# A change to a kernel

A Trainium2 kernel in raw Bass. Each change is traced through the code before it is run; then its result is given, and at the end why.

## The inputs

From the reference program:

~~~python
D_MODEL = 1024
BATCH = 1
SEQ = 512
DEPTH = 1
N_MIXERS = 2
N_META = 16
FOX_HEADS = 16
FOX_HEAD_DIM = D_MODEL // FOX_HEADS
FOX_Q_BLOCK = 128
HGRN_EXPAND = 128
HGRN_HEADS = D_MODEL // HGRN_EXPAND
HGRN_DK = HGRN_EXPAND
HGRN_DV = D_MODEL // HGRN_HEADS
HGRN_CHUNK = 64
FFN_HIDDEN = -(-8 * D_MODEL // (3 * 256)) * 256
N_FOX = (DEPTH + N_MIXERS - 1) // N_MIXERS
N_HGRN = DEPTH // N_MIXERS
EPS = 1e-6
GLA_HEADS = 4
GLA_DK = D_MODEL // 2 // GLA_HEADS
GLA_DV = D_MODEL // GLA_HEADS
GLA_GATE_RANK = 16
GLA_GATE_TAU = 16.0
GLA_CHUNK = 64
GLA_IN = 2 * GLA_HEADS * GLA_DK + GLA_HEADS * GLA_DV + GLA_GATE_RANK + GLA_HEADS * GLA_DV
MLA_HEADS = 8
MLA_NOPE = 128
MLA_ROPE = 64
MLA_V = D_MODEL // MLA_HEADS
MLA_Q_LORA = D_MODEL // 4
MLA_KV_LORA = D_MODEL // 8
MLA_IN = MLA_Q_LORA + MLA_KV_LORA + MLA_ROPE
MLA_SCALE = (MLA_NOPE + MLA_ROPE) ** -0.5
ROPE_THETA = 10000.0
Q_BLOCK = 128
MOE_GROUPS = 8
MOE_PER_GROUP = 8
MOE_EXPERTS = MOE_GROUPS * MOE_PER_GROUP
def setup_inputs(seed=0):
    out = dict(first_inputs(seed))
    for name, value in second_inputs(seed + 1).items():
        if name != "x":
            out[name + "_2"] = value
    return out
def setup_inputs(seed=0):
    import zlib
    import numpy as np
    out = dict(_drawn_inputs(seed))
    spreads = {}
    factors = {'attn_norm': 3.454, 'fox_q_norm': 5.936, 'fox_k_norm': 4.235, 'ffn_norm': 4.125}
    for name, (base, spread) in spreads.items():
        noise = np.random.default_rng([zlib.crc32(name.encode()), seed]).standard_normal(out[name].shape)
        drawn = base * np.exp(spread * noise) if base else spread * noise
        out[name] = __import__('jax').numpy.asarray(drawn.astype(out[name].dtype))
    for name, factor in factors.items():
        out[name] = (out[name] * factor).astype(out[name].dtype)
    return out
~~~

## The kernel

This version passes the check below. Parts that the changes do not touch are left out, as marked.

~~~python
from contextlib import ExitStack
import concourse.bass as bass
from concourse import mybir
F32 = mybir.dt.float32
F32R = mybir.dt.float32r
I32 = mybir.dt.int32
U32 = mybir.dt.uint32
ALU = mybir.AluOpType
ACT = mybir.ActivationFunctionType
AX = mybir.AxisListType.X
P = 128
EPS = 1e-6
NEG = -1e30
W_SLOTS = 2
CK_SLOTS = 4
# ... lines 16 to 18 left out
class Count:
    def __init__(self, eng, sem):
        self.eng, self.sem, self.n = eng, sem, 0
# ... lines 22 to 24 left out
    def wait(self):
        self.eng.wait_ge(self.sem, self.n)
    def link(self, ins):
        self.inc(ins)
        self.wait()
def wait(eng, sem, value):
    if not isinstance(value, int) or value > 0:
        eng.wait_ge(sem, value)
def program(nc, x, meta_tokens, attn_norm, ffn_norm, final_norm, fox_w_in, fox_b_f, fox_q_norm, fox_k_norm,
            fox_w_out, ffn_w_in, ffn_w_out, attn_norm_2, ffn_norm_2, final_norm_2, gla_w_in, gla_w_gate,
            gla_b_gate, gla_out_norm, gla_w_o, moe_w_group, moe_w_expert, moe_w1, moe_w3, moe_w2, out):
    _, SEQ, D = x.shape
    META = meta_tokens.shape[0]
    T = SEQ // P
    KD = D // P
    HEADS = fox_b_f.shape[1]
    HD = D // HEADS
# ... lines 42 to 49 left out
    CH = 64
# ... lines 51 to 65 left out
    with ExitStack() as ctx:
# ... lines 67 to 71 left out
        def bank(b, n=1):
            return ps[:, b * 512:(b + n) * 512]
# ... lines 74 to 78 left out
        xres_t = sb("xres", T * D)
        hT_t, hTr = with_halves("hT", KD * SEQ, 0, KD * SEQ)
        xn_t = sb("xn", T * D)
# ... lines 82 to 86 left out
        qgain = sb("qgain", 1)
        kgain = sb("kgain", 1)
        bf = sb("bf", HEADS)
# ... lines 90 to 92 left out
        tri = sb("tri", P)
        strict = sb("strict", P)
        ones = sb("ones", P)
        amask = sb("amask", P)
        gmask = sb("gmask", P)
        ss = sb("ss", 8)
        rstd = sb("rstd", 8)
        ssq = sb("ssq", 9 * HEADS)
        rsq = sb("rsq", 9 * HEADS)
        zf = sb("zf", 5 * HEADS)
        zt = sb("zt", 5 * HEADS)
        cc = sb("cc", 5 * HEADS)
        ncc = sb("ncc", 5 * HEADS)
# ... lines 106 to 113 left out
        xres = xres_t[:, :].rearrange("p (t d) -> p t d", t=T)
        hT = wring[:, W_SLOTS * 4096:].rearrange("p (k s) -> p k s", k=KD)
        hTh = [hTr[:, k * SEQ:(k + 1) * SEQ] for k in range(KD)]
        xn = xn_t[:, :].rearrange("p (t d) -> p t d", t=T)
# ... lines 118 to 133 left out
        scr = [arena[:, 4096:5120], arena[:, 5120:6144]]
# ... lines 135 to 139 left out
        hTl_first = [bigr[:, (k // 2) * 4 * D + 3 * D + (k % 2) * SEQ:(k // 2) * 4 * D + 3 * D + (k % 2 + 1) * SEQ] for k in range(KD)]
# ... lines 141 to 167 left out
        s_ms = sem("mean_square_ready")
        s_pw = sem("root_taken")
        s_dve = sem("dve_self")
        s_act = sem("act_self")
        s_ss = sem("squares_summed")
        s_xn = sem("normed")
# ... lines 174 to 176 left out
        s_mB = sem("proj_done")
        s_eA = sem("proj_out_act")
        s_eD = sem("proj_out_dve")
# ... lines 180 to 183 left out
        s_sqh = sem("head_squares")
        s_rs = sem("head_rstd")
        s_lf = sem("forget_log")
        s_cps = sem("decay_sums")
        s_c = sem("decay_ready")
# ... lines 189 to 199 left out
        s_res = sem("residual_added")
# ... lines 201 to 203 left out
        s_x2 = sem("x2_ready")
# ... lines 205 to 261 left out
        def add_tile(name, cols, parts, release=None, ends=None):
            w = len(tiles)
            slot = w % W_SLOTS
            k = max(a + n for a, n, _, _ in parts)
            view = wring[:, slot * 4096:slot * 4096 + k * cols].rearrange("p (k n) -> p k n", k=k)
            slot_count[slot] += 16 * len(parts)
            if release is None:
                chunk_at[name] = len(chunks)
                for c in range(k if cols == 512 else 1):
                    chunks.append((name, c) if cols == 512 else (name, None))
                    if ends is None or c < k - 1 and cols == 512:
                        n_ck[0] += 1
                        released.append((s_ck, n_ck[0]))
                    else:
                        released.append(ends)
                release = (s_lo, len(chunks))
            tiles.append((slot, [(view[:, a:a + n, c:c + s.shape[2]], s) for a, n, c, s in parts], release))
            tile_at[name], tile_ready[name] = view, (s_w[slot], slot_count[slot])
        unitsB = []
        for name, c0, n in (("k", D, 2), ("q", 0, 2), ("f", 4 * D, 1), ("v", 2 * D, 2), ("g", 3 * D, 2)):
# ... lines 282 to 288 stand in the diff
                cols = HEADS if name == "f" else 512
                parts = [(0, KD, 0, W0[:, :, c0 + j * 512:c0 + j * 512 + cols])]
                if name == "g":
                    add_tile(f"{name}{j}", cols, parts, release=(s_mg, T * (j + 1)))
                else:
                    add_tile(f"{name}{j}", cols, parts, ends=(s_mB, len(unitsB)))
        attn_end = len(chunks)
# ... lines 296 to 298 left out
        n_ck[0] -= CK_SLOTS - 1
# ... lines 300 to 315 left out
        n_ck[0] -= CK_SLOTS - 1
        unitsG = []
        for name, c0, n in (("a", 2 * QK + D, 1), ("q", 0, 1), ("k", QK, 1), ("v", 2 * QK, 2), ("r", 2 * QK + D + RANK, 2)):
            for j in range(n):
                if name == "a":
                    unitsG.append((name, 0, 0, "D"))
                elif name != "r":
                    for t in range(T):
                        unitsG.append((name, j, t, {"q": "A", "k": "D", "v": "D"}[name]))
# ... lines 325 to 333 left out
        for j in range(2):
            add_tile(f"gwo{j}", 512, [(0, KD, 0, WGO[:, :, j * 512:(j + 1) * 512])],
                     ends=(s_mO, n_out + 4 * (j + 1)))
# ... lines 337 to 342 stand in the diff
        def chunk_views(c):
            name, k = chunks[c]
            src = tile_at[name] if k is None else tile_at[name][:, k, :]
            o = (c % CK_SLOTS) * 1024
# ... lines 347 to 352 left out
        def high_half(act, c):
            name, k = chunks[c]
            src, hi, _ = chunk_views(c)
            if c == chunk_at[name]:
                act.wait_ge(*tile_ready[name])
            if c >= CK_SLOTS:
                act.wait_ge(*released[c - CK_SLOTS])
            if c == attn_end:
# ... lines 361 to 364 left out
        def low_half(pool, c):
            src, hi, lo = chunk_views(c)
            pool.wait_ge(s_hi, c + 1)
            pool.tensor_tensor(lo, src, hi, ALU.subtract).then_inc(s_lo, 1)
# ... lines 369 to 375 left out
        def evacs(units, u):
            return sum(v[3] == units[u][3] for v in units[:u + 1])
# ... lines 378 to 433 left out
        def _(sp):
            for t in range(T):
                sp.dma_start(xres[:, t, :], x[0, t * P:(t + 1) * P, :]).then_inc(s_x[t], 16)
# ... lines 437 to 463 left out
            for t in range(T):
                sp.wait_ge(s_fin, t + 1)
                sp.dma_start(out[0, t * P:(t + 1) * P, :], xres[:, t, :]).then_inc(s_out, 16)
            sp.wait_ge(s_out, 16 * T)
        @block.scalar
        def _(act):
# ... lines 470 to 485 left out
            act.dma_start(gainrow[:, :], final_norm.rearrange("(a n) -> a n", a=1).to_broadcast([P, D])).then_inc(s_row, 16)
            squared = [0]
            def squares(n, t, src, rows=P):
                n = squared[0]
                squared[0] += 1
                wait(act, s_ss, n - 1)
                act.activation(scr[n % 2][0:rows, :], src, ACT.Square, accum_out=ss[0:rows, t:t + 1]).then_inc(s_ss, 1)
# ... lines 493 to 505 left out
            squares(0, T, metax, META)
            high_halves(0, CK_SLOTS, lambda c: None)
            act.wait_ge(s_small, 16 * len(small))
            tp_out(0, gcols[:, 0:KD])
            def headsq(n, src, rows=P):
                if n >= 2:
                    act.wait_ge(s_rs, n - 1)
                act.activation(scr[n % 2][0:rows, :], src, ACT.Square).then_inc(s_sqh, 1)
            def proj_out(tile):
                for u, (name, j, t, eng) in enumerate(unitsB):
                    if eng == "A" and (name, j) == tile:
                        act.wait_ge(s_mB, u + 1)
                        o = {"q": 0, "k": D, "v": 2 * D}[name] + j * 512
                        if t == T:
                            act.copy(mkv[0:META, o - D:o - D + 512], bank(u % 8)[0:META, :]).then_inc(s_eA, 1)
                        else:
                            act.copy(qkvg[:, t, o:o + 512], bank(u % 8)).then_inc(s_eA, 1)
            q_end = chunk_at["f0"] - 1
            def before_chunk(c):
                for tile in (("k", 0), ("k", 1), ("q", 0), ("q", 1), ("v", 0)):
# ... lines 526 to 544 stand in the diff
                if h >= 2 and i == 0:
                    act.wait_ge(s_S, T * (h - 1))
                dst, gain, n = ((QT[h % 2][0:HA, :], qgain, SEQ), (KT[h % 2][0:HA, META:META + SEQ], kgain, SEQ),
                                (KT[h % 2][0:HA, 0:META], kgain, META))[i]
                act.activation(dst, bank(QB)[0:HA, 0:n], ACT.Copy, scale=gain[0:HA, :]).then_inc(s_qkA, 1)
            def exps(s):
# ... lines 551 to 555 left out
                act.activation(Pb[s % 3][:, 0:n], sbank(s, 0, n), ACT.Exp,
                               bias=mxn[:, 64 + s:65 + s], accum_out=rsum[:, s:s + 1]).then_inc(s_exp, 1)
# ... lines 558 to 564 left out
            act.wait_ge(s_rs, 9)
            act.wait_ge(s_c, 1)
# ... lines 567 to 578 left out
            high_halves(attn_end, attn_end + CK_SLOTS, lambda c: None)
            tp_out(1, None)
            def norm(n, done):
                for t in range(T):
                    act.wait_ge(*done(t))
                    squares(n, t, xres[:, t, :])
            high_halves(attn_end + CK_SLOTS, wo_end, lambda c: None)
            norm(2, lambda t: (s_res, 5 + t))
            high_halves(wo_end, wo_end + CK_SLOTS, lambda c: None)
            tp_out(2, gcols[:, KD:2 * KD])
            def silus(c):
                for j in range(FT // 2):
                    if chunk_at[f"in{j}"] + KD - 1 + CK_SLOTS == c:
                        for f in (2 * j, 2 * j + 1):
                            act.wait_ge(s_mH, f + 1)
                            if f >= 2:
# ... lines 595 to 604 stand in the diff
                for u, (name, j, t, eng) in enumerate(unitsG):
                    if name == kind:
                        act.wait_ge(s_mG, u + 1)
                        if name == "q":
                            act.activation(qT[:, t, :], bank(u % 8), ACT.Copy, scale=float(GK) ** -0.5).then_inc(s_gA, 1)
                        else:
                            act.activation(gz[:, t, :], bank(u % 8), ACT.Identity, bias=bgate[:, t:t + 1]).then_inc(s_gA, 1)
            def factors(h):
                act.wait_ge(s_gdv, 3 * h + 1)
                act.activation(tmp1, tmp1, ACT.Exp).then_inc(s_gac, 1)
                act.wait_ge(s_gac, 7 * h + 1)
                act.activation(tmp1, tmp1, ACT.Ln, bias=1.0).then_inc(s_gac, 1)
# ... lines 617 to 619 left out
                act.activation(Ex[0], D1, ACT.Exp, scale=1 / TAU).then_inc(s_gac, 1)
                act.activation(Ex[1], D1, ACT.Exp, scale=-1 / TAU).then_inc(s_gac, 1)
                act.activation(Ex[2], gg[:, h, :], ACT.Exp, scale=1 / TAU).then_inc(s_gac, 1)
                act.activation(Ex[3], D2, ACT.Exp, scale=1 / TAU).then_inc(s_gac, 1)
                act.activation(decay[:, h * NCH:(h + 1) * NCH].rearrange("p (c a) -> p c a", a=1),
                               gg[:, h, :].rearrange("p (c s) -> p c s", c=NCH)[:, :, CH - 1:CH],
                               ACT.Exp, scale=1 / TAU).then_inc(s_gac, 1)
# ... lines 627 to 637 left out
            for t in range(T):
# ... lines 639 to 641 left out
                for h in range(GH):
                    act.wait_ge(s_in, (2 * t + 2) * GH)
                    n = t * GH + h
                    wait(act, s_gss, n - 1)
# ... lines 646 to 650 left out
            for t in range(T):
                act.wait_ge(s_res, 29 + t)
# ... lines 653 to 658 left out
            act.activation(xw[:, T:2 * T], xw[:, T:2 * T], ACT.Exp).then_inc(s_rte, 1)
            def xT_out(b, j):
                act.wait_ge(s_mx1, b + 1)
                wait(act, s_gu, b - 1)
                act.copy(xeT[j % 2].rearrange("p k c -> p (k c)"), bank(j % 2)[:, 0:KD * C]).then_inc(s_mxA, 1)
            def silu(b, j):
                act.wait_ge(s_gu, b + 1)
                wait(act, s_mhid, b - 1)
# ... lines 667 to 696 left out
            for t in range(T):
                act.wait_ge(s_x2, T + t + 1)
                squares(6, t, xres[:, t, :])
        @block.tensor
        def _(pe):
            def transposes(n, ready, added=0):
                if added:
                    pe.wait_ge(s_res, added)
# ... lines 705 to 724 left out
            pe.wait_ge(s_xn, T + 1)
# ... lines 726 to 729 left out
            def free(units, u, sA, sD):
                if u >= 8:
                    v = u - 8
                    pe.wait_ge(sA if units[v][3] == "A" else sD, evacs(units, v))
            def project(units, first, name, j, n, hTl, moving, sA, sD, done):
                mine = [u for u, v in enumerate(units) if v[:2] == (name, j)]
                tile = ("g" if n else "") + f"{name}{j}"
                for k in range(KD):
# ... lines 738 to 740 left out
                    for u in mine:
                        t = units[u][2]
                        if k == 0:
                            free(units, u, sA, sD)
# ... lines 745 to 747 left out
                            last = three(bank(u % 8)[0:P if t < T else META, :], x, w, k == 0, k == KD - 1)
                        else:
                            last = three(bank(u % 8), cut(w, t * P, (t + 1) * P), (hTh[k], hTl[k]), k == 0, k == KD - 1)
                        if k == KD - 1:
# ... lines 752 to 758 stand in the diff
                u = [v[0] for v in unitsB].index("f")
                w = chunk("f0", None)
                free(unitsB, u, s_eA, s_eD)
                for t in range(T + 1):
                    for k in range(KD):
                        x = (hTh[k][:, t * P:(t + 1) * P], hTl_first[k][:, t * P:(t + 1) * P]) if t < T else (hTm_h[:, k, :], hTm_l[:, k, :])
                        last = three(bank(u % 8)[0:P if t < T else META, t * HEADS:(t + 1) * HEADS], x,
                                     tuple(v[:, k, :] for v in w), k == 0, k == KD - 1)
                last.then_inc(s_mB, 1)
            def banks_free(units, sA, sD):
# ... lines 769 to 786 stand in the diff
                    pe.wait_ge(s_stage, h + 1)
                wait(pe, s_qkA, 3 * h + i)
                if i == 2:
                    last = pe.transpose(bank(QB)[0:HA, 0:META], kam[h % 2][0:META, :], ident[0:META, 0:META])
# ... lines 791 to 815 left out
            def pv(s):
                h, i = divmod(s, T)
                pe.wait_ge(s_ptA, s + 1)
                wait(pe, s_o, s)
# ... lines 820 to 825 left out
            def gate_step(s):
# ... lines 827 to 831 left out
                if k == 0:
                    wait(pe, s_eg, g)
# ... lines 834 to 882 left out
            for f0, f1 in halves:
                for i in range(f0 // 2, f1 // 2):
                    for k in range(KD):
# ... lines 886 to 888 left out
                        if k == 0:
                            if i == 1:
                                pe.wait_ge(s_tpD, 3 * KD + 1)
                            elif 2 * i - f0 < 4 and f0:
                                pe.wait_ge(s_res, 8 + (2 * i - f0) * 2 + 4)
# ... lines 894 to 934 left out
            for c in range(NCH):
                t, r = divmod(c, 2)
                rows = slice(r * CH, (r + 1) * CH)
                for h in range(GH):
                    if c < NCH - 1:
                        if c >= 1:
                            pe.wait_ge(s_S2, (c - 1) * GH + (h | 1) + 1)
                        pe.matmul(ubank(h, c), kst[rows, h, t, :],
                                  gv[rows, t, h * GV:(h + 1) * GV], start=True, stop=True).then_inc(s_U, 1)
# ... lines 944 to 954 left out
                    for n in (2 * (c * GH + h), 2 * (c * GH + h) + 1):
# ... lines 956 to 959 left out
                        if k == 0:
                            wait(pe, s_er, u - 1)
# ... lines 962 to 997 left out
            def A(b, j, n):
                pe.wait_ge(s_xe[j % 4], n)
                wait(pe, s_mxA, b - 1)
                tokens(j, j % 4)
            def gate_up(j, slot):
                w13, _ = eslot(slot)
# ... lines 1004 to 1009 left out
            def B(b, j, n_w):
                pe.wait_ge(s_ew[j], n_w)
                pe.wait_ge(s_mxA, b + 1)
                wait(pe, s_mhid, b - 1)
# ... lines 1014 to 1020 left out
            def Ct(b, j):
                pe.wait_ge(s_mhid, b + 1)
                wait(pe, s_mhTe, b)
# ... lines 1024 to 1031 left out
            def Dy(b, j):
                pe.wait_ge(s_mhTe, b + 1)
                wait(pe, s_myA, b - 1)
                wait(pe, s_myD, b - 1)
# ... lines 1036 to 1067 left out
        def _(dve):
            me = Count(dve, s_dve)
            roots = Count(dve, s_ms)
            def rms_scale(dst, src, n):
                roots.inc(dve.tensor_scalar(dst, src, 1.0 / n, EPS, ALU.mult, ALU.add))
                dve.wait_ge(s_pw, roots.n)
            def tp_out(n, gain):
                for k in range(KD):
                    dve.wait_ge(s_tpA, KD * n + k + 1)
                    lo = (hTl_later if n else hTl_first)[k]
                    if gain is not None:
                        dve.scalar_tensor_tensor(out=lo, in0=bank(k), scalar=gain[:, k:k + 1], in1=hTh[k], op0=ALU.mult,
# ... lines 1080 to 1094 stand in the diff
            dve.wait_ge(s_small, 16 * 9)
            tp_out(0, gcols[:, 0:KD])
            dve.wait_ge(s_tp, KD + 1)
            me.link(dve.tensor_tensor(hTm, bank(0)[:, 0:KD * META].rearrange("p (k s) -> p k s", k=KD),
                                      gcols[:, 0:KD].unsqueeze(2).to_broadcast([P, KD, META]), ALU.mult))
            me.link(dve.tensor_copy(hTm_h, hTm))
# ... lines 1101 to 1141 stand in the diff
                i = s % T
                n = META + P * (i + 1)
                dve.wait_ge(s_S, s + 1)
                me.link(dve.tensor_tensor(sbank(s, n - P, n), sbank(s, n - P, n), amask[:, :], ALU.add))
                me.link(dve.tensor_reduce(mxn[:, s:s + 1], sbank(s, 0, n), AX, ALU.max))
                dve.tensor_scalar(mxn[:, 64 + s:65 + s], mxn[:, s:s + 1], -1.0, None, ALU.mult).then_inc(s_mx, 1)
            def attn_out(s):
                h, i = divmod(s, T)
                me.link(dve.reciprocal(rinv[:, s:s + 1], rsum[:, s:s + 1]))
                dve.wait_ge(s_pv, s + 1)
                dve.tensor_scalar(xn[:, i, h * HD:(h + 1) * HD], bank(OB)[:, 0:HD], rinv[:, s:s + 1], None, ALU.mult).then_inc(s_o, 1)
            def gate_out(g):
# ... lines 1154 to 1167 stand in the diff
            gate_out(2 * T - 1)
            dve.wait_ge(s_o, NS)
            for t in range(T):
                dve.wait_ge(s_sig, t + 1)
                dve.tensor_tensor(xn[:, t, :], xn[:, t, :], qkvg[:, t, 3 * D:], ALU.mult).then_inc(s_og, 1)
            tp_out(1, None)
            def residual(base, norm, swap=0):
                for j in range(2):
                    for t in range(T):
                        dve.wait_ge(s_mO, base + j * T + t + 1)
                        d = xres[:, t, j * 512:(j + 1) * 512]
                        dve.tensor_tensor(d, d, bank(4 * (j ^ swap) + t), ALU.add).then_inc(s_res, 1)
                        if j and t and norm:
                            norm(t - 1)
                if norm:
                    norm(T - 1)
            def norm_tile(n_ss, n_res):
                def norm(t):
                    dve.wait_ge(s_res, n_res + T + t + 1)
                    dve.wait_ge(s_ss, n_ss + t + 1)
                    rms_scale(rstd[:, t:t + 1], ss[:, t:t + 1], D)
                    dve.tensor_scalar(xn[:, t, :], xres[:, t, :], rstd[:, t:t + 1], None, ALU.mult).then_inc(s_xn, 1)
                return norm
            residual(0, norm_tile(5, 0))
            tp_out(2, gcols[:, KD:2 * KD])
            def hidden_values(f0, f1):
                for f in range(f0, f1):
                    dve.wait_ge(s_silu, f + 1)
                    wait(dve, s_act, f - 1)
                    dve.tensor_tensor(prod[f % 2], sg[f % 2], bank((2 * f + 1) % 8), ALU.mult).then_inc(s_hid, 1)
                    dve.wait_ge(s_hid, f + 1)
                    me.link(dve.tensor_copy(act_h[f - f0], prod[f % 2]))
                    dve.tensor_tensor(act_l[f - f0], prod[f % 2], act_h[f - f0], ALU.subtract).then_inc(s_act, 1)
# ... lines 1201 to 1215 stand in the diff
                    if (name, j) != (kind, jj):
                        continue
                    dve.wait_ge(s_mG, u + 1)
                    b = bank(u % 8)
                    if name == "a":
                        dve.tensor_copy(alrT[0:RANK, :], b[0:RANK, :]).then_inc(s_gD, 1)
                    elif name == "k":
# ... lines 1223 to 1225 left out
            def logs(h):
# ... lines 1227 to 1230 left out
                me.link(dve.scalar_tensor_tensor(out=gz[:, h, :], in0=gz[:, h, :], scalar=0.0, in1=tmp1, op0=ALU.min, op1=ALU.subtract))
                me.link(dve.tensor_tensor_scan(gg[:, h, :], reset[:, :], gz[:, h, :], 0.0, ALU.mult, ALU.add))
                g3 = gg[:, h, :].rearrange("p (c s) -> p c s", c=NCH)
                dve.tensor_tensor(D1.rearrange("p (c s) -> p c s", c=NCH), g3, g3[:, :, CH // 2:CH // 2 + 1].to_broadcast([P, NCH, CH]),
                                  ALU.subtract).then_inc(s_gdv, 1)
                dve.tensor_tensor(D2.rearrange("p (c s) -> p c s", c=NCH), g3[:, :, CH - 1:CH].to_broadcast([P, NCH, CH]), g3,
                                  ALU.subtract).then_inc(s_gdv, 1)
            gla_proj_out("a", 0)
            zl = max(u for u, v in enumerate(unitsG) if v[0] == "z")
            dve.wait_ge(s_gA, evacs(unitsG, zl))
# ... lines 1241 to 1250 left out
            for h in range(GH):
                dve.wait_ge(s_gU, 2 * h + 2)
                dve.tensor_tensor(atm[:, h, :, :], bank(4 + h).rearrange("p (t s) -> p t s", t=T),
                                  gmask[:, :].unsqueeze(1).to_broadcast([P, T, P]), ALU.mult).then_inc(s_atm, 1)
# ... lines 1255 to 1263 left out
            for c in range(NCH):
                if c < NCH - 1:
                    for h in range(GH):
# ... lines 1267 to 1273 left out
                        else:
                            dve.scalar_tensor_tensor(out=St[:, h, (c + 1) % 2, :], in0=St[:, h, c % 2, :],
                                                     scalar=decay[:, h * NCH + c:h * NCH + c + 1], in1=u,
                                                     op0=ALU.mult, op1=ALU.add).then_inc(s_S2, 1)
# ... lines 1278 to 1281 left out
            def moe_input(t):
                dve.wait_ge(s_row2, 16)
                dve.wait_ge(s_res, 24 + T + t + 1)
                dve.wait_ge(s_ss, 17 + t + 1)
# ... lines 1286 to 1301 left out
            me.wait()
            for t in range(T):
                me.inc(dve.max_index(gi_u[:, t * 8:t * 8 + 8], gm8[:, t, :], lg[:, t, 0:GROUPS]))
            me.wait()
# ... lines 1306 to 1312 left out
            me.wait()
# ... lines 1314 to 1316 left out
            me.wait()
            dve.tensor_tensor(xw[:, T:2 * T], em8[:, :, 1], em8[:, :, 0], ALU.subtract).then_inc(s_oh, 1)
# ... lines 1319 to 1321 left out
            dve.tensor_tensor(ohs, oh[0], oh[1], ALU.add).then_inc(s_oh, 1)
# ... lines 1323 to 1334 left out
            me.wait()
# ... lines 1336 to 1347 left out
            me.wait()
# ... lines 1349 to 1369 left out
            me.wait()
            dve.memset(ovf[0:1, 0:1], 0.0).then_inc(s_tabs, 1)
            def hid(b, j):
                dve.wait_ge(s_msl, b + 1)
                wait(dve, s_mhT, b - 1)
# ... lines 1375 to 1385 left out
            def hT_out(b, j):
                dve.wait_ge(s_mhT, b + 1)
                wait(dve, s_my, b - 1)
# ... lines 1389 to 1412 left out
            for t in range(T):
# ... lines 1414 to 1416 left out
                dve.scalar_tensor_tensor(out=xres[:, t, :], in0=yv[:, 1, t, :], scalar=gates[:, T + t:T + t + 1], in1=xres[:, t, :],
                                         op0=ALU.mult, op1=ALU.add).then_inc(s_x2, 1)
            for t in range(T):
                dve.wait_ge(s_x2, T + t + 1)
                dve.wait_ge(s_ss, 21 + t + 1)
# ... lines 1422 to 1425 left out
        def _(pool):
# ... lines 1427 to 1434 left out
            me.wait()
# ... lines 1436 to 1438 left out
            me.inc(pool.affine_select(out=tri[:, :], in_=tri[:, :], compare_op=ALU.is_ge, fill=0.0, base=0,
# ... lines 1440 to 1446 left out
            me.wait()
            me.inc(pool.memset(gmask[0:CH, CH:P], 0.0))
            me.wait()
            pool.memset(ss[:, 7:8], 0.0).then_inc(s_cst, 1)
            rooted = Count(pool, s_pw)
            def root(v):
                pool.wait_ge(s_ms, rooted.n + 1)
                rooted.inc(pool.tensor_tensor(v, v, half[0:v.shape[0], 0:v.shape[1]], ALU.pow))
            def row_roots():
                for t in range(T):
                    root(rstd[:, t:t + 1])
            row_roots()
            root(rstd[0:META, T:T + 1])
# ... lines 1460 to 1466 stand in the diff
                me.inc(pool.memset(qa[b][:, :, HD:HD + 1], 1.0))
                me.inc(pool.memset(ka[b][:, :, HD + 1:HA], 1.0))
# ... lines 1469 to 1474 stand in the diff
            c3 = cc[:, 0:T * H].rearrange("p (t h) -> p t h", t=T)
            n3 = ncc[:, 0:T * H].rearrange("p (t h) -> p t h", t=T)
            for h in range(H):
# ... lines 1478 to 1480 left out
                pool.tensor_tensor(qa[b][:, :, 0:HD], qkvg[:, :, h * HD:(h + 1) * HD],
                                   rq[:, :, h:h + 1].to_broadcast([P, T, HD]), ALU.mult)
                pool.tensor_copy(qa[b][:, :, HD + 1:HA], c3[:, :, h:h + 1])
                pool.tensor_tensor(ka[b][:, :, 0:HD], qkvg[:, :, D + h * HD:D + (h + 1) * HD],
                                   rk_[:, :, h:h + 1].to_broadcast([P, T, HD]), ALU.mult)
                pool.tensor_copy(ka[b][:, :, HD:HD + 1], n3[:, :, h:h + 1])
                pool.tensor_tensor(kam[b][0:META, 0:HD], mkv[0:META, h * HD:(h + 1) * HD],
                                   rsq[0:META, 8 * H + h:8 * H + h + 1].to_broadcast([META, HD]), ALU.mult)
                pool.tensor_copy(kam[b][0:META, HD:HD + 1], ncc[0:META, T * H + h:T * H + h + 1]).then_inc(s_stage, 1)
# ... lines 1490 to 1497 stand in the diff
            pool.wait_ge(s_tp, KD * 4 + 1)
            me.link(pool.memset(reset[:, :], 1.0))
            pool.memset(reset[:, :].rearrange("p (c s) -> p c s", c=NCH)[:, :, 0:1], 0.0).then_inc(s_reset, 1)
            kl = max(u for u, v in enumerate(unitsG) if v[0] == "k")
            ends = [ffn_end + c for c in F_POOL] + [gla_end]
            for h in range(GH):
                low_halves(ends[h - 1] if h else ffn_end + CK_SLOTS, ends[h])
                if h == 0:
                    pool.wait_ge(s_gD, evacs(unitsG, kl))
# ... lines 1507 to 1509 left out
                me.wait()
                pool.tensor_tensor(qT[:, h, :], qT[:, h, :], Ex[0], ALU.mult)
                pool.tensor_tensor(kT[:, h, :], kT[:, h, :], Ex[1], ALU.mult).then_inc(s_gpl, 1)
            for t in range(T):
                pool.wait_ge(s_er, 2 * t + 2)
                v = gr[:, t, :].rearrange("p (h n) -> p h n", h=GH)
                pool.tensor_tensor(v, v, outn[:, :].unsqueeze(1).to_broadcast([P, GH, GV]), ALU.mult).then_inc(s_gr, 1)
                root(ssg[:, 32 + t * GH:32 + (t + 1) * GH])
            low_halves(gla_end, len(chunks))
            row_roots()
            for t in range(T):
                pool.wait_ge(s_hnrow, t + 1)
                pool.dma_start(hn_dram[t * P:(t + 1) * P, :], xn[:, t, :]).then_inc(s_hnd, 16)
            pool.dma_start(gainrow[:, :], final_norm_2.rearrange("(a n) -> a n", a=1).to_broadcast([P, D])).then_inc(s_row2, 16)
# ... lines 1524 to 1532 left out
            pool.tensor_scalar(ovc, ovc, 0.5, None, ALU.add).then_inc(s_cst, 1)
# ... lines 1534 to 1541 left out
            def gather(b, j, n):
                j = j % 4
                wait(pool, s_mx1, b - 3)
# ... lines 1545 to 1608 left out
def kernel(**inputs):
# ... lines 1610 to 1615 left out
    for name in _INS:
        a = _np.ascontiguousarray(inputs[name])
        arrays[f"in_{name}_dram"] = a
        args.append(nc.dram_tensor(f"in_{name}_dram", a.shape, _mybir.dt.from_np(a.dtype), kind="ExternalInput").ap())
    args.append(nc.dram_tensor("out_0_dram", inputs["x"].shape, _mybir.dt.float32, kind="ExternalOutput").ap())
# ... lines 1621 to 1623 left out
~~~

## The check

Each version is built for the chip and then run in the instruction-level simulator with its race detector on. The run must end, and the outputs must be finite and agree with the reference within bounds. A version can fail by a data race, a semaphore race, a deadlock, NaN or inf, wrong values, a read of memory that it has not written, or a refusal by the build. The simulator fills memory that was never written with NaN and refuses most reads of bytes that still belong to an earlier tile.

## Change 1, to the kernel above

~~~diff
--- before.py
+++ after.py
@@ -282,7 +282,9 @@
             for j in range(n):
                 if name == "f":
                     unitsB.append((name, j, 0, "D"))
-                else:
+                elif name == "v" and j == 1:
+                    unitsB.append(("c", 0, 0, "D"))
+                if name != "f":
                     for t in range(T + (name in "kv")):
                         if name != "g":
                             unitsB.append((name, j, t, "AD"[t % 2]))
@@ -337,6 +339,7 @@
         NR = GROUPS + EXPERTS
         add_tile("rt", NR, [(0, KD, 0, moe_w_group[0].rearrange("(k p) n -> p k n", p=P)),
                             (0, KD, GROUPS, moe_w_expert[0].rearrange("(k p) n -> p k n", p=P))], release=(s_rt, 1))
+        NORMS = [(0, 0)] + [v for t in range(1, T) for v in ((0, t), (1, t - 1))] + [(1, T - 1)]
         def last_together(end):
             for c in range(end - CK_SLOTS, end):
                 released[c] = released[end - 1]
@@ -526,19 +529,21 @@
                     if chunk_at[f"{tile[0]}{tile[1]}"] + KD - 1 + CK_SLOTS == c:
                         proj_out(tile)
                 n = c - (q_end + CK_SLOTS + 1)
+                if n == 1:
+                    act.wait_ge(s_lf, 1)
+                    act.activation(zt[:, :], zt[:, :], ACT.Exp).then_inc(s_lf, 1)
+                    act.wait_ge(s_lf, 2)
+                    act.activation(zt[:, :], zt[:, :], ACT.Ln, bias=1.0).then_inc(s_lf, 1)
                 if n == 0:
                     act.wait_ge(s_eA, sum(v[3] == "A" and v[0] in "qk" for v in unitsB))
                     act.wait_ge(s_eD, sum(v[3] == "D" and v[0] in "qk" for v in unitsB))
+                n = c - (q_end + CK_SLOTS + 4)
                 if 0 <= n < 2 * T:
                     headsq(n, qkvg[:, n % T, n // T * D:(n // T + 1) * D])
                 elif n == 2 * T:
                     headsq(n, mkv[0:META, 0:D], META)
             high_halves(CK_SLOTS, attn_end, before_chunk)
             proj_out(("v", 1))
-            act.wait_ge(s_lf, 1)
-            act.activation(zt[:, :], zt[:, :], ACT.Exp).then_inc(s_lf, 1)
-            act.wait_ge(s_lf, 2)
-            act.activation(zt[:, :], zt[:, :], ACT.Ln, bias=1.0).then_inc(s_lf, 1)
             NS = HEADS * T
             def qk_out(h, i):
                 act.wait_ge(s_qkt, 3 * h + i + 1)
@@ -595,10 +600,12 @@
                                 act.wait_ge(s_hid, f - 1)
                             act.activation(sg[f % 2], bank((2 * f) % 8), ACT.Silu).then_inc(s_silu, 1)
             high_halves(wo_end + CK_SLOTS, ffn_end, silus)
-            norm(3, lambda t: (s_res, 21 + t))
-            for t in range(T):
-                act.wait_ge(s_x2, t + 1)
-                squares(4, t, xres[:, t, :])
+            for second, t in NORMS:
+                if second:
+                    act.wait_ge(s_x2, t + 1)
+                else:
+                    act.wait_ge(s_res, 21 + t)
+                squares(3 + second, t, xres[:, t, :])
             high_halves(ffn_end, ffn_end + CK_SLOTS, lambda c: None)
             tp_out(3, gcols[:, 2 * KD:3 * KD])
             def gla_proj_out(kind):
@@ -752,7 +759,24 @@
                             last.then_inc(done, 1)
                     if k < KD - 1:
                         last.then_inc(s_ck, 1)
-            for name, j in (("k", 0), ("k", 1), ("q", 0), ("q", 1), ("f", 0), ("v", 0), ("v", 1)):
+            def cumulated():
+                pe.wait_ge(s_lf, 4)
+                u = [v[0] for v in unitsB].index("c")
+                free(unitsB, u, s_eA, s_eD)
+                b = bank(u % 8)
+                H = HEADS
+                for t in range(T):
+                    o = b[:, t * H:(t + 1) * H]
+                    pe.matmul(o, ones[0:META, :], zf[0:META, T * H:(T + 1) * H], start=True, stop=False)
+                    for j in range(t):
+                        pe.matmul(o, ones[:, :], zf[:, j * H:(j + 1) * H], start=False, stop=False)
+                    pe.matmul(o, tri[:, :], zf[:, t * H:(t + 1) * H], start=False, stop=True)
+                pe.matmul(b[0:META, T * H:(T + 1) * H], tri[0:META, 0:META], zf[0:META, T * H:(T + 1) * H],
+                          start=True, stop=True).then_inc(s_mB, 1)
+            for name, j in (("k", 0), ("k", 1), ("q", 0), ("q", 1), ("f", 0), ("v", 0), ("c", 0), ("v", 1)):
+                if name == "c":
+                    cumulated()
+                    continue
                 if name != "f":
                     project(unitsB, (name, j) == ("k", 0), name, j, 0, hTl_first, True, s_eA, s_eD, s_mB)
                     continue
@@ -769,18 +793,6 @@
                 pe.wait_ge(sA, sum(v[3] == "A" for v in units))
                 pe.wait_ge(sD, sum(v[3] == "D" for v in units))
             banks_free(unitsB, s_eA, s_eD)
-            pe.wait_ge(s_lf, 4)
-            b = bank(0)
-            H = HEADS
-            for t in range(T):
-                o = b[:, t * H:(t + 1) * H]
-                pe.matmul(o, ones[0:META, :], zf[0:META, T * H:(T + 1) * H], start=True, stop=False)
-                for j in range(t):
-                    pe.matmul(o, ones[:, :], zf[:, j * H:(j + 1) * H], start=False, stop=False)
-                pe.matmul(o, tri[:, :], zf[:, t * H:(t + 1) * H], start=False, stop=True)
-            pe.matmul(b[0:META, T * H:(T + 1) * H], tri[0:META, 0:META], zf[0:META, T * H:(T + 1) * H],
-                      start=True, stop=True).then_inc(s_cps, 1)
-            pe.wait_ge(s_c, 1)
             NS = HEADS * T
             def qk(h, i):
                 if i == 0:
@@ -1080,15 +1092,15 @@
                                                  op1=ALU.subtract).then_inc(s_tpD, 1)
                     else:
                         dve.tensor_tensor(lo, bank(k), hTh[k], ALU.subtract).then_inc(s_tpD, 1)
-            def whole_hT(lows):
-                for k in range(KD):
+            def whole_hT(lows, which=range(KD)):
+                for k in which:
                     dve.tensor_tensor(hT[:, k, :], hTh[k], lows[k], ALU.add).then_inc(s_hf, 1)
-            def normed(n_ss):
-                for t in range(T):
-                    dve.wait_ge(s_ss, n_ss + t + 1)
-                    rms_scale(rstd[:, t:t + 1], ss[:, t:t + 1], D)
-                    dve.tensor_scalar(xn[:, t, :], xres[:, t, :], rstd[:, t:t + 1], None, ALU.mult).then_inc(s_xn, 1)
-            normed(0)
+            def normed_tile(t, n_ss):
+                dve.wait_ge(s_ss, n_ss)
+                rms_scale(rstd[:, t:t + 1], ss[:, t:t + 1], D)
+                dve.tensor_scalar(xn[:, t, :], xres[:, t, :], rstd[:, t:t + 1], None, ALU.mult).then_inc(s_xn, 1)
+            for t in range(T):
+                normed_tile(t, t + 1)
             dve.wait_ge(s_ss, T + 1)
             rms_scale(rstd[0:META, T:T + 1], ss[0:META, T:T + 1], D)
             dve.tensor_scalar(metan, metax, rstd[0:META, T:T + 1], None, ALU.mult).then_inc(s_xn, 1)
@@ -1101,41 +1113,43 @@
             dve.tensor_tensor(hTm_l, hTm, hTm_h, ALU.subtract).then_inc(s_tpD, 1)
             H = HEADS
             me.link(dve.memset(zf[:, :], 0.0))
+            me.link(dve.memset(qgain[HD:P, :], 1.0))
+            me.link(dve.memset(kgain[HD:P, :], 1.0))
+            me.link(dve.tensor_scalar(qgain[0:HD, :], qgain[0:HD, :], float(HD) ** -0.5, None, ALU.mult))
             for u, (name, j, t, eng) in enumerate(unitsB):
-                if eng == "D":
-                    dve.wait_ge(s_mB, u + 1)
-                    b = bank(u % 8)
-                    if name == "f":
-                        dve.tensor_tensor(zf[0:META, T * H:], b[0:META, T * H:(T + 1) * H], bf[0:META, :], ALU.add)
-                        dve.tensor_tensor(zf[:, 0:T * H].rearrange("p (t h) -> p t h", t=T), b[:, 0:T * H].rearrange("p (t h) -> p t h", t=T),
-                                          bf[:, :].unsqueeze(1).to_broadcast([P, T, H]), ALU.add).then_inc(s_eD, 1)
-                        dve.wait_ge(s_eD, evacs(unitsB, u))
-                        dve.scalar_tensor_tensor(out=zt[:, :], in0=zf[:, :], scalar=-1.0, in1=zf[:, :], op0=ALU.mult, op1=ALU.min).then_inc(s_lf, 1)
-                        for n in range(9):
-                            rows = P if n < 8 else META
-                            dve.wait_ge(s_sqh, n + 1)
-                            dve.tensor_reduce(ssq[0:rows, n * H:(n + 1) * H], scr[n % 2][0:rows, :].rearrange("p (h d) -> p h d", h=H),
-                                              AX, ALU.add).then_inc(s_rs, 1)
-                        continue
+                if eng != "D":
+                    continue
+                dve.wait_ge(s_mB, u + 1)
+                b = bank(u % 8)
+                if name == "f":
+                    dve.tensor_tensor(zf[0:META, T * H:], b[0:META, T * H:(T + 1) * H], bf[0:META, :], ALU.add)
+                    dve.tensor_tensor(zf[:, 0:T * H].rearrange("p (t h) -> p t h", t=T), b[:, 0:T * H].rearrange("p (t h) -> p t h", t=T),
+                                      bf[:, :].unsqueeze(1).to_broadcast([P, T, H]), ALU.add).then_inc(s_eD, 1)
+                    dve.wait_ge(s_eD, evacs(unitsB, u))
+                    dve.scalar_tensor_tensor(out=zt[:, :], in0=zf[:, :], scalar=-1.0, in1=zf[:, :], op0=ALU.mult, op1=ALU.min).then_inc(s_lf, 1)
+                    dve.wait_ge(s_lf, 3)
+                    dve.scalar_tensor_tensor(out=zf[:, :], in0=zf[:, :], scalar=0.0, in1=zt[:, :], op0=ALU.min, op1=ALU.subtract).then_inc(s_lf, 1)
+                elif name == "c":
+                    n = T * H
+                    me.link(dve.memset(cc[:, :], 0.0))
+                    dve.tensor_copy(cc[:, 0:n], b[:, 0:n])
+                    dve.tensor_copy(cc[0:META, n:], b[0:META, n:n + H]).then_inc(s_eD, 1)
+                    dve.wait_ge(s_eD, evacs(unitsB, u))
+                    dve.tensor_scalar(ncc[:, :], cc[:, :], -1.0, None, ALU.mult).then_inc(s_c, 1)
+                    for n in range(9):
+                        rows = P if n < 8 else META
+                        dve.wait_ge(s_sqh, n + 1)
+                        dve.tensor_reduce(ssq[0:rows, n * H:(n + 1) * H], scr[n % 2][0:rows, :].rearrange("p (h d) -> p h d", h=H),
+                                          AX, ALU.add).then_inc(s_rs, 1)
+                    dve.wait_ge(s_rs, 9)
+                    rms_scale(rsq[:, 0:8 * H], ssq[:, 0:8 * H], HD)
+                    rms_scale(rsq[0:META, 8 * H:], ssq[0:META, 8 * H:], HD)
+                else:
                     o = {"q": 0, "k": D, "v": 2 * D}[name] + j * 512
                     if t == T:
                         dve.tensor_copy(mkv[0:META, o - D:o - D + 512], b[0:META, :]).then_inc(s_eD, 1)
                     else:
                         dve.tensor_copy(qkvg[:, t, o:o + 512], b).then_inc(s_eD, 1)
-            dve.wait_ge(s_rs, 9)
-            rms_scale(rsq[:, 0:8 * H], ssq[:, 0:8 * H], HD)
-            rms_scale(rsq[0:META, 8 * H:], ssq[0:META, 8 * H:], HD)
-            me.link(dve.memset(qgain[HD:P, :], 1.0))
-            me.link(dve.memset(kgain[HD:P, :], 1.0))
-            me.link(dve.tensor_scalar(qgain[0:HD, :], qgain[0:HD, :], float(HD) ** -0.5, None, ALU.mult))
-            dve.wait_ge(s_lf, 3)
-            dve.scalar_tensor_tensor(out=zf[:, :], in0=zf[:, :], scalar=0.0, in1=zt[:, :], op0=ALU.min, op1=ALU.subtract).then_inc(s_lf, 1)
-            dve.wait_ge(s_cps, 1)
-            n = T * H
-            me.link(dve.memset(cc[:, :], 0.0))
-            me.link(dve.tensor_copy(cc[:, 0:n], bank(0)[:, 0:n]))
-            me.link(dve.tensor_copy(cc[0:META, n:], bank(0)[0:META, n:n + H]))
-            dve.tensor_scalar(ncc[:, :], cc[:, :], -1.0, None, ALU.mult).then_inc(s_c, 1)
             NS = HEADS * T
             dve.wait_ge(s_cst, 1)
             def rowmax(s):
@@ -1154,14 +1168,15 @@
                 j, t = divmod(g, T)
                 dve.wait_ge(s_mg, g + 1)
                 dve.tensor_copy(qkvg[:, t, 3 * D + j * 512:3 * D + (j + 1) * 512], bank(GB)).then_inc(s_eg, 1)
-            dve.wait_ge(s_mB, len(unitsB))
-            whole_hT(hTl_first)
             rowmax(0)
+            whole_hT(hTl_first, range(1))
             for s in range(NS):
                 if s % KD == 0 and s:
                     gate_out(s // KD - 1)
                 if s + 1 < NS:
                     rowmax(s + 1)
+                if s + 1 < KD:
+                    whole_hT(hTl_first, range(s + 1, s + 2))
                 if s:
                     attn_out(s - 1)
             attn_out(NS - 1)
@@ -1201,15 +1216,17 @@
             def second_input(t):
                 dve.wait_ge(s_row, 16)
                 dve.wait_ge(s_res, 16 + T + t + 1)
-                dve.wait_ge(s_ss, 9 + t + 1)
+                dve.wait_ge(s_ss, 10 + NORMS.index((0, t)))
                 rms_scale(rstd[:, t:t + 1], ss[:, t:t + 1], D)
                 dve.scalar_tensor_tensor(out=xres[:, t, :], in0=xres[:, t, :], scalar=rstd[:, t:t + 1], in1=gainrow[:, :],
                                          op0=ALU.mult, op1=ALU.mult).then_inc(s_x2, 1)
+                if t:
+                    normed_tile(t - 1, 10 + NORMS.index((1, t - 1)))
             hidden_values(*halves[0])
             residual(8, None)
             hidden_values(*halves[1])
             residual(16, second_input, 1)
-            normed(13)
+            normed_tile(T - 1, 10 + NORMS.index((1, T - 1)))
             tp_out(3, gcols[:, 2 * KD:3 * KD])
             def gla_proj_out(kind, jj):
                 for u, (name, j, t, eng) in enumerate(unitsG):
@@ -1460,7 +1477,7 @@
             def low_halves(first, end):
                 for c in range(first, end):
                     low_half(pool, c)
-            low_halves(0, attn_end)
+            low_halves(0, attn_end - 1)
             H = HEADS
             pool.wait_ge(s_rs, 9)
             for b in range(2):
@@ -1469,6 +1486,7 @@
                 me.inc(pool.memset(kam[b][0:META, HD + 1:HA], 1.0))
             root(rsq[:, 0:8 * H])
             root(rsq[0:META, 8 * H:])
+            low_halves(attn_end - 1, attn_end)
             pool.wait_ge(s_c, 1)
             rq = rsq[:, 0:4 * H].rearrange("p (t h) -> p t h", t=T)
             rk_ = rsq[:, 4 * H:8 * H].rearrange("p (t h) -> p t h", t=T)
@@ -1490,8 +1508,8 @@
             low_halves(attn_end, wo_end)
             row_roots()
             low_halves(wo_end, ffn_end)
-            row_roots()
-            row_roots()
+            for _, t in NORMS:
+                root(rstd[:, t:t + 1])
             low_halves(ffn_end, ffn_end + CK_SLOTS)
             pool.wait_ge(s_x2, T)
             pool.dma_start(gainrow[:, :], ffn_norm_2.to_broadcast([P, D])).then_inc(s_row2, 16)
~~~

### Trace

1. Hunks in order.
 - 282: unit `("c", 0, 0, "D")` enters `unitsB` before v1.
 - 337: `NORMS`, a list of (second, t).
 - 526: ACT does Exp/Ln on `zt` at n == 1; `headsq` starts 3 chunks later.
 - 595: ACT squares follow `NORMS` (`s_ss`, `s_x2`, `s_res`).
 - 752, 769: `cumulated()` moves between v0 and v1, in bank u % 8, counting `s_mB`; the waits on `s_c` and increments of `s_cps` go.
 - 1080, 1101: DVE gets `normed_tile`, gains earlier, and a "c" branch with `cc`, `ncc`, `ssq`, `rsq`.
 - 1154: `whole_hT` is spread over the attention steps; the wait `s_mB >= len(unitsB)` goes.
 - 1201: `second_input` also calls `normed_tile(t - 1)`.
 - 1460, 1490: Pool delays the low half of the last attention chunk; roots follow `NORMS`.

2. Unit numbers. With T = 4: k0 is 0-4, k1 5-9, q0 10-13, q1 14-17, f 18, v0 19-23, c 24, v1 25-29. PE order is the same, so `s_mB` reaches 24 after v0, 25 after c and 30 at the end. `ends=(s_mB, len(unitsB))` gives v0 24 and v1 30. ACT's `proj_out` filters on eng "A", so name "c" never reaches its dictionary.

3. Bank of c: 24 % 8 = 0. `free` looks at unit 16 (q1, t=2, A), copied by ACT at c = 35. v1 takes banks 1-5 and needs units 17-21, where 18 is f on DVE and 19, 21 are ACT copies. None is bank 0, so the DVE read of c does not meet v1's writes. Bank 0's next use follows `banks_free`, whose D sum now counts c.

4. Can ACT deadlock? Chunks: k0 0-7, k1 8-15, q0 16-23, q1 24-31, f 32, v0 33-40, v1 41-48; `attn_end` = 49, `q_end` = 31. Exp/Ln falls at c = 37 and needs `s_lf >= 1`, from DVE after f (`s_mB >= 19`), which needs chunk 32 only. `headsq(0..8)` falls at c = 39..47, inside range(4, 49). `headsq(2)` at c = 41 waits `s_rs >= 1`. DVE gives it in branch c after `s_mB >= 25`: v0 needs chunks to 40, whose high halves precede c = 41. Cumulation needs `s_lf >= 4`, set by DVE in branch f. No circle there.

5. Last trips: `headsq(8)` at c = 47 waits `s_rs >= 7`, which needs seven squares, issued by c = 45. PE at v1 k=0 needs v0's ACT copies, made at c = 44, while chunk 45's high half is what waits on chunk 41. That closes.

6. Does DVE, held in branch c by `rms_scale`, stop Pool? Pool does low halves 0-47, waits `s_rs >= 9`, roots twice, then chunk 48. Chunk 47's high half needs chunk 43 consumed by PE, with no v1 evacuation involved. The ninth square is issued at c = 47. Had Pool asked for chunk 48 first there would still be no need of DVE past its reductions, which stand before `rms_scale`; either way it moves.

7. `s_lf` increments: DVE 1, ACT 2, ACT 3, DVE 4, each behind a wait on the former. `zf` is rewritten after `s_lf >= 3`, hence after the read making `zt`. PE reads it at 4. `tri` and `ones` are Pool results completed by `me.wait()` before any `s_lo` increment that PE has waited for.

8. `cc`: memset is linked; the two copies write disjoint ranges, and only the second increments `s_eD`. Is the first complete at `ncc`? ScalarE and VectorE queues are strict FIFO in the Trainium skill's PSUM page, and the wait after the second copy stands behind both. Its DVE page warns about reads with no semaphore; here `dve.wait_ge(s_eD, evacs(unitsB, u))` lies between. The gains are linked before `s_c`, which ACT awaits.

9. Removed `s_c` wait on PE: `qk` waits `s_stage`, and Pool stages after `s_c >= 1`. Staging can now overlap v1's last matmuls. The address lines of `qa`, `ka` are left out; the memsets of their columns already stood before that point in the old order, ungated by `s_mB`.

10. Removed `s_mB` wait before `whole_hT`: `rowmax(0)` waits `s_S >= 1`, a PE matmul behind every projection. `hTl_first[k]` lies in the g columns of `qkvg`. DVE reads k = 0, then k = 1..7 at s = 0..6; the first `gate_out(0)` is at s = 8. So every low half is read before being overwritten. `gate_step`'s wait on `s_hf` is left out; a per-k wait proceeds, a wait for all eight at step 0 could circle. Its increments are one per k, and nothing printed decides more.

11. `NORMS` = (0,0),(0,1),(1,0),(0,2),(1,1),(0,3),(1,2),(1,3). Nine squares precede, so index i ends at `s_ss` 10+i. `second_input(0)` waits 10; (1) waits 11 then 12; (2) 13, 14; (3) 15, 16; the last 17. DVE's roots come in the same order as Pool's. ACT for (0,2) needs `s_res >= 23`; `norm(1)` is called after the j=1, t=2 add, and `norm(2)` after t=3's. `normed_tile(1)` needs index 4, whose predecessor (0,2) is available. No circle. Later bases of 17 still hold.

12. Data in that part: ACT overwrites `ss[:, t]` after `s_x2 >= t+1`, hence after DVE read it. `normed_tile(t-1)` reads `xres` after `s_ss`, which follows `s_x2`. Pool refills `gainrow` after `s_x2 >= T`.

13. Could the third transposes start too soon? `s_xn` for tile 0 now comes before the j=1, t=3 add has necessarily read bank 3 (swap puts j=1 in banks 0-3). `transposes` has `if added: pe.wait_ge(s_res, added)`, but its loop and the third call are left out. With k outermost, bank 0 needs all four tiles, and bank 3 follows the last add; with t outermost, `added` must be set. Not settled by printed lines.

14. Weighing: every printed count, bank and wait closes. The riskiest new accesses are the early `xn` tiles against bank 3, guarded perhaps by `added`, and the spread `whole_hT`, closed against overwriting by `gate_out` starting at s = 8. No printed line yields a fault, so a pass is forecast, with a race at the third transposes as the main residue.

Verdict before the run: it passes the check (chance of passing: 72 in 100).

### Result

The version failed with a data race.

~~~text
RaceCondition: Single-core race (core 0)
READ(rsq) without proper synchronization with prior op WRITE(rsq) which is Pool instruction #80, but this READ is only synchronized with Pool instructions through #79.
Prior Instruction I-9491 :  PL TensorTensor wait:S[mean_square_ready]>=7 out=[dt.float32@rsq_set+128:[[144, 16], [1, 16]]] in=[dt.float32@rsq_set+128:[[144, 16], [1, 16]], dt.float32@half_set:[[144, 16], [1, 16]]] op=AluOpType.pow  update:S[root_taken]++1
Current Instruction I-9499 :  PL TensorTensor out=[dt.float32@arena_set+1056:[[6144, 16], [1, 64]]] in=[dt.float32@mkv_set:[[2048, 16], [1, 64]], dt.float32@rsq_set+128:[[144, 16], [0, 64]]] op=AluOpType.mult 
~~~

## Trying a fix

Pool instruction #80 is `root(rsq[0:META, 8 * H:])`: it waits `mean_square_ready` >= 7 (T + 1 earlier roots, then two) and increments `root_taken`. The unordered read is the staging product of `mkv` and `rsq` that writes the arena. Only #79 is proved finished, because DVE waited for its root before raising `s_ms` to 7. Formerly DVE incremented `s_c` after both `rms_scale` calls, so Pool's `pool.wait_ge(s_c, 1)` also covered the seventh root. The change puts the `ncc` line with its `s_c` increment before the reductions and both calls, and that cover is gone. Pool needs its own wait for `s_pw` >= 7. `rooted.wait()` beside the `s_c` wait supplies it for every staging read.

~~~diff
--- before.py
+++ after.py
@@ -1489,4 +1489,5 @@
             low_halves(attn_end - 1, attn_end)
             pool.wait_ge(s_c, 1)
+            rooted.wait()
             rq = rsq[:, 0:4 * H].rearrange("p (t h) -> p t h", t=T)
             rk_ = rsq[:, 4 * H:8 * H].rearrange("p (t h) -> p t h", t=T)
~~~

At that line `rooted.n` is 7, raised only by Pool's own roots already issued, so the wait ends without a further DVE step, and the next root comes after it. It also covers the memsets of `qa`, `ka` and `kam` before the roots. What remains is what the race may have hidden: the left-out `s_hf` wait in `gate_step` and the guard of the third transposes against bank 3. These keep the forecast moderate. Chance of passing: 77 in 100.

The patched version passed the check.

The run confirms that a Pool wait for the seventh `root_taken` count closes the reported pair, and no second fault showed; the patched version was not run on a chip. The patch removes the reported race by restoring the order that `s_c` used to carry. If only the checker objects, as is likely for this pair on a chip, the added wait changes no value there. It gives up no part of the change, since `root` has already waited for DVE by then. What the forecast says of `gate_step` and the third transposes touches left-out lines.

## Why change 1 failed

The deciding rule is the message's: a Pool read needs synchronization with the earlier Pool write, and standing on one engine does not supply it. Before the change each `rms_scale` ended in `dve.wait_ge(s_pw, roots.n)` ahead of `s_c`.

On a chip, both operands start at partition 0 and span 16 partitions, so the same Q7 core writes and reads. The Trainium skill's GPSIMD page places the hazard between different cores, and its TensorE page calls each Q7 strict FIFO. Likely only the checker objects; not run on a chip.

The trace in hindsight. Step 9 fell short. Its "Pool stages after `s_c >= 1`" is true, but it looked only at what PE lost and at whether staging could overlap v1's matmuls. It did not ask whether `s_c` still carried what it carried before.

The hunk shows that it does not: the removed lines have both `rms_scale` calls on `rsq` above `.then_inc(s_c, 1)`, and the added "c" branch has them below it. Step 6 even named `rms_scale` and Pool's two roots, but asked only about deadlock. Step 8 asked for a semaphore between a write and a read on one DVE queue; the same question was never put to Pool's root and its staging read.

Step 14's "every printed count, bank and wait closes" and "No printed line yields a fault" are therefore false. Step 13's open question about bank 3 stands in code that the patched version keeps, and that version passed in the simulator. The counts of steps 2, 4 and 11 hold.

To carry over. When a semaphore increment moves earlier on its engine, list what had completed before it in the old order and check each waiter for reads that relied on that. Include Pool reading its own earlier result, where the checker wants a wait.
